# A change to a kernel

A Trainium2 kernel in raw Bass. Each change is traced through the code before it is run; then its result is given, and at the end why.

## The inputs

From the reference program:

~~~python
D_MODEL = 1024
BATCH = 1
SEQ = 256
DEPTH = 2
HEAD_DIM = 64
N_HEADS = D_MODEL // HEAD_DIM
D_FF = 4 * D_MODEL
DECAY_LORA = 64
AAA_LORA = 64
GATE_LORA = 160
N_SHIFT_MIX = 6
BLOCK_Q = 128
N_A_LAYERS = DEPTH // 2
N_B_LAYERS = DEPTH - N_A_LAYERS
NORM_EPS = 1e-6
GN_EPS = 64e-5
N_MIXERS = 2
NEG = -1e30
D_FF_2 = 4 * D_MODEL
RET_HEADS = 4
RET_DK = D_MODEL // RET_HEADS
RET_DV = 2 * RET_DK
RET_CHUNK = 128
RET_THETA = 10000.0
RET_IN = 2 * RET_HEADS * RET_DK + 2 * RET_HEADS * RET_DV
MOBA_HEADS = 8
MOBA_DH = D_MODEL // MOBA_HEADS
MOBA_BLOCK = 256
MOBA_TOPK = 3
MOBA_QCHUNK = 8
ROPE_THETA = 500000.0
ROPE_DIM = MOBA_DH // 4
MOBA_IN = 3 * MOBA_HEADS * MOBA_DH
_drawn_inputs = setup_inputs
def setup_inputs(seed=0):
    out = dict(first_inputs(seed))
    for name, value in second_inputs(seed + 1).items():
        if name != "x":
            out[name + "_2"] = value
    return out
def setup_inputs(seed=0):
    import zlib
    import numpy as np
    out = dict(_drawn_inputs(seed))
    spreads = {}
    factors = {'rwkv_w1': 8.0,
     'rwkv_w2': 8.0,
     'rwkv_a0': 2.977,
     'rwkv_a1': 3.052,
     'rwkv_a2': 3.171,
     'rwkv_k_k': 4.025,
     'rwkv_lnx_w': 2.787,
     'rwkv_lnx_b': 5.155,
     'kv_norm_g': 2.99,
     'k_norm_g': 5.84,
     'attn_norm_g': 5.918,
     'q_norm_g': 6.089,
     'ln_mlp_post_1_2': 2.787,
     'ln_mix_post_1_2': 2.904}
    for name, (base, spread) in spreads.items():
        noise = np.random.default_rng([zlib.crc32(name.encode()), seed]).standard_normal(out[name].shape)
        drawn = base * np.exp(spread * noise) if base else spread * noise
        out[name] = __import__('jax').numpy.asarray(drawn.astype(out[name].dtype))
    for name, factor in factors.items():
        out[name] = (out[name] * factor).astype(out[name].dtype)
    return out
~~~

## The kernel

This version passes the check below. Parts that the changes do not touch are left out, as marked.

~~~python
from contextlib import ExitStack
import numpy as np
import concourse.bass as bass
from concourse import mybir
F32 = mybir.dt.float32
F32R = mybir.dt.float32r
ACT = mybir.ActivationFunctionType
ALU = mybir.AluOpType
AXX = mybir.AxisListType.X
P = 128
D = 1024
T = 256
FF = 4096
MT = T // P
KT = D // P
RAW_RING, SPLIT_RING = 4, 2
UK, UN = 4, 512
NH = 16
HD = 64
LORA, GATE = 64, 160
RET_H, RET_DV = 4, 512
MOBA_H, MOBA_D = 8, 128
ROPE = 32
# ... lines 24 to 50 left out
U0, CHUNK0, READ_COUNT, UNITS = plan()
# ... lines 52 to 123 left out
def build(nc, a, out):
    with ExitStack() as ctx:
        def sb(name, shape, dt=F32):
            return ctx.enter_context(nc.sbuf_tensor(name, shape, dt))
        def sem(name):
            return ctx.enter_context(nc.semaphore(name))
        X = sb("X", [P, MT, D])
        raw = sb("raw", [P, RAW_RING, UK, UN])
        whi = sb("whi", [P, SPLIT_RING, UK, UN], F32R)
        wlo = sb("wlo", [P, SPLIT_RING, UK, UN], F32R)
# ... lines 134 to 145 left out
        psum = [ctx.enter_context(nc.psum_tensor(f"bank{i}", [P, 512], F32)) for i in range(8)]
# ... lines 147 to 157 left out
        def bank_kt(b):
            return psum[b][:, :].rearrange("p (a t) -> p a t", a=2)
        norm_ss = small[:, 18:22].rearrange("p (m n) -> p m n", m=2)
        norm_ms, norm_rstd = small[:, 2:4], small[:, 4:6]
        norm_sd = small[:, 6:8]
        post_ss = small[:, 8:12].rearrange("p (m n) -> p m n", m=2)
        post_ms, post_sd, post_rstd = small[:, 12:14], small[:, 14:16], small[:, 16:18]
        eps_col = small[:, 22:23]
        norm_v, norm_w = small[:, 24:26], small[:, 26:28]
        bonus = small[:, 32:64]
        state_scale = small[:, 64:72]
# ... lines 169 to 174 stand in the diff
        XM = [at(6144, KT, T), at(4096, KT, T)]
        XA = at(14592, KT, T)
        w1s, a1s, g1s = at(8192, KT, LORA), at(8704, KT, LORA), at(9216, KT, GATE)
        w2s, a2s, g2a, g2b = at(10496, D), at(11520, D), at(12544, D), at(13568, D)
        QUARTER = GATE - P
        rT, kT, V, G = at(14592, KT, T), at(16640, KT, T), at(18688, MT, D), at(20736, MT, D)
# ... lines 181 to 205 left out
        ones, mids = at(24064, P), small[:, 104:120].unsqueeze(2)
        SPREAD = at(23040, KT, P)
        fK, fKP, fV, fQ = at(0, KT, T), at(8240, NH, T), at(12336, MT, D), at(14384, KT, T)
        fSQ, negc, frn = at(16432, KT, T), at(18480, T), at(18736, T)
        fQ2 = [fQ, fSQ]
        wf, fz, fl = at(18992, KT, NH), at(19120, T), at(19376, T)
        fc, fbias = at(19632, T), at(7600, 1)
        fL, fE, fPT = at(19888, 2, 384), at(20656, 2, 384), at(21424, 2, 384)
        fO, fCAUSAL = at(22192, MT, D), at(7200, 384)
# ... lines 215 to 220 left out
        POST = at(20224, 2, D)
        PTMP = at(22272, 2, MT, UN)
        mQ, mCOS, mSIN, mSWAP, mCAUSAL = at(0, KT, T), at(2048, T), at(2304, T), at(2560, ROPE), at(2592, 384)
        mTMP, mTMP2 = at(2976, 2, T), at(3488, 2, T)
        mK, mV = at(7168, KT, T), at(9216, MT, D)
        mRB = at(4000, T)
# ... lines 227 to 235 stand in the diff
        post_in, out_done = sem("post_in"), sem("out_done")
        ss_done, ms_done, sd_done, rstd_done, xn_ready = (sem(n) for n in (
            "ss_done", "ms_done", "sd_done", "rstd_done", "xn_ready"))
        xn_act = sem("xn_act")
        turned, turned_hi, turned_lo, hT_ready = sem("turned"), sem("turned_hi"), sem("turned_lo"), sem("hT_ready")
        residual, eps_ready = sem("residual"), sem("eps_ready")
        row_ready, half_done = sem("row_ready"), sem("half_done")
        pss_done, pms_done, psd_done, ptmp_done = (sem(n) for n in (
            "pss_done", "pms_done", "psd_done", "ptmp_done"))
        up_done, up_low, up_sum, square_done, h_hi, h_lo = (sem(n) for n in (
            "up_done", "up_low", "up_sum", "square_done", "h_hi", "h_lo"))
        dve_step, pool_step = sem("dve_step"), sem("pool_step")
        first_mixed, first_hi, first_lo, mixed, mix_hi, mix_lo, lora1, lora1_act, lora2, lora2_read = (sem(n) for n in (
            "first_mixed", "first_hi", "first_lo", "mixed", "mix_hi", "mix_lo", "lora1", "lora1_act", "lora2", "lora2_read"))
        lw_ready, centred, exps_ready, sq_ready, sums_ready, sums_ms, sums_sd, rn_ready, rn_spread, spread_read = (
            sem(n) for n in ("lw_ready", "centred", "exps_ready", "sq_ready", "sums_ready", "sums_ms", "sums_sd",
                             "rn_ready", "rn_spread", "spread_read"))
        bonus_prod, bonus_sum, bonus_read, prepared, rho_ready, scale_ready = (sem(n) for n in (
            "bonus_prod", "bonus_sum", "bonus_read", "prepared", "rho_ready", "scale_ready"))
        pair_prod, pair_masked, half_prod, half_ready, inv_prod, inv_doubled, step_prod, doubled = (sem(n) for n in (
            "pair_prod", "pair_masked", "half_prod", "half_ready", "inv_prod", "inv_doubled", "step_prod", "doubled"))
        first_masked, level_masked, bonus_copied, bonus_turned = (sem(n) for n in (
            "first_masked", "level_masked", "bonus_copied", "bonus_turned"))
        beta_prod, beta_ready, turn_prod, ti_ready, tt_ready, corner_prod, corner_ready, p1_prod, p1_ready, \
            t12_prod, t12_ready, t22_ready = (sem(n) for n in (
                "beta_prod", "beta_ready", "turn_prod", "ti_ready", "tt_ready", "corner_prod",
                "corner_ready", "p1_prod", "p1_ready", "t12_prod", "t12_ready", "t22_ready"))
        rhs_prod, rhs_ready, sa_prod, sa_ready, y_prod, y_ready, keys_turned, keys_ready, state_prod, \
            state_ready = (sem(n) for n in (
                "rhs_prod", "rhs_ready", "sa_prod", "sa_ready", "y_prod", "y_ready",
                "keys_turned", "keys_ready", "state_prod", "state_ready"))
        kappa_ready, cleared = sem("kappa_ready"), sem("cleared")
        y_centred, y_squared, gn_ms, gn_sd, y_done, gate_ready = (sem(n) for n in (
            "y_centred", "y_squared", "gn_ms", "gn_sd", "y_done", "gate_ready"))
        wf_hi, wf_lo, f_prod, f_z, f_abs, f_ln, negc_ready, zeroed, bias_in = (sem(n) for n in (
            "wf_hi", "wf_lo", "f_prod", "f_z", "f_abs", "f_ln", "negc_ready", "zeroed", "bias_in"))
        logits, masked, maxed, expd, e_turned, pt_ready, av_prod, att_out = (sem(n) for n in (
            "logits", "masked", "maxed", "expd", "e_turned", "pt_ready", "av_prod", "att_out"))
        rope_swapped, rope_cos, roped = sem("rope_swapped"), sem("rope_cos"), sem("roped")
        rotated, scores, decayed, ret_prod, ret_ss, ret_ms, ret_sd, ret_out = (sem(n) for n in (
            "rotated", "scores", "decayed", "ret_prod", "ret_ss", "ret_ms", "ret_sd", "ret_out"))
        block = ctx.enter_context(nc.Block())
        def raw_full(u):
            return 16 * (u // RAW_RING + 1)
        @block.sync
        def _(sp):
            def load_unit(name, u, row):
                if u >= RAW_RING:
                    sp.wait_ge(lo_done, u - RAW_RING + 1)
                sp.dma_start(raw[:, u % RAW_RING].rearrange("p k n -> p (k n)"), a["w_" + name][row])\
                    .then_inc(raw_landed[u % RAW_RING], 16)
            for q in range(4):
                m, f = q % 2, q // 2
                sp.dma_start(X[:, m, f * UN:(f + 1) * UN], a["x"][:, m, f * UN:(f + 1) * UN]).then_inc(x_in[q], 16)
# ... lines 290 to 321 left out
            for i in range(4):
                m, h = i // 2, i % 2
                sp.wait_ge(residual, 28 + i + 1)
                sp.dma_start(out[0, m * P:(m + 1) * P, h * UN:(h + 1) * UN], X[:, m, h * UN:(h + 1) * UN])\
# ... lines 326 to 328 left out
        def _(act):
            done = [0]
            def hi_unit(u):
                act.wait_ge(raw_landed[u % RAW_RING], raw_full(u))
# ... lines 333 to 338 stand in the diff
                    done[0] += 1
            def square(name, q):
                n, m, f = NORM0[TI[name]], q % 2, q // 2
                if RESIDUALS[name]:
                    act.wait_ge(residual, RESIDUALS[name])
                else:
                    act.wait_ge(x_in[q], 16)
                if q >= 2:
                    act.wait_ge(ss_done, 4 * n + q - 1)
                act.activation(JUNK[:, m], X[:, m, f * UN:(f + 1) * UN], ACT.Square,
                               accum_out=norm_ss[:, m, f:f + 1]).then_inc(ss_done, 1)
            def root(name):
# ... lines 351 to 358 stand in the diff
                    s = slice(f * UN, (f + 1) * UN)
                    act.activation(XN[:, 1, s], X[:, 1, s], ACT.Copy, scale=norm_rstd[:, 1:2]).then_inc(xn_act, 1)
            def fetch(func, i=0):
                act.activation(small[:, i:i + 1], eps_col, func)
            def turn_hi(name, banks=None):
                i = TI[name]
                _, g, kt, _, half = TURNS[i]
                for b in banks or range(kt // 2):
# ... lines 367 to 370 left out
                    if g is None:
                        x = turn_slot(name, b)
                        act.activation(XH[:, x:x + 2], src, ACT.Copy).then_inc(turned_hi, 1)
# ... lines 374 to 378 left out
            def read_chunk(name, n, put, ahead=False):
                g, kt = CHUNK0[name] + n, dict((q[0], q[1]) for q in GEMMS)[name]
                ue = U0[name] + (n + 1) * kt // UK
                hi_upto(ue + 1)
                act.wait_ge(unit_used, ue)
                if ahead:
                    hi_upto(ue + 2)
                for j in range(2):
                    put(n, j, psum[(g % 2) * 2 + j]).then_inc(acc_read["act"], 1)
# ... lines 388 to 402 left out
            def by_token(dst, func=ACT.Copy):
                return lambda n, j, b: act.activation(dst[:, j, n * UN:(n + 1) * UN], b[:, :], func,
                                                      scale=norm_rstd[:, j:j + 1])
            def mlp(i, after):
                b, name, t0 = U0[f"mlp{i}"], f"mlp{i}", 4 * MLP_STEPS * i
                def low_half(t):
                    if t % 4 < 3:
                        act.wait_ge(up_done, (t0 + t) // 4 * 3 + t % 4 + 1)
                    else:
                        act.wait_ge(unit_used, b + (t - 3 if t > 3 else 2))
                    if t0 + t >= 4:
                        act.wait_ge(up_sum, t0 + t - 3)
                    act.activation(UPL[:, t % 4], psum[up_bank(t)][:, T:2 * T], ACT.Copy).then_inc(up_low, 1)
                def hidden_hi(t):
                    act.wait_ge(square_done, t0 + t + 1)
                    act.activation(XH[:, KT + t % 8], HID[:, t % 4], ACT.Copy).then_inc(h_hi, 1)
# ... lines 419 to 435 left out
                hi_upto(b + MLP_UNITS)
                if after:
                    hi_upto(b + MLP_UNITS + 1)
# ... lines 439 to 459 stand in the diff
                act.wait_ge(sums_ms, i + 1)
                r = rn if i == 0 else frn
                act.activation(r, r, ACT.Sqrt).then_inc(sums_sd, 1)
            def attention(a0, heads, L, E, PT, name):
                for h in range(heads + 1):
                    if h < heads:
                        act.wait_ge(maxed, a0 + h + 1)
                        if h >= 2:
                            act.wait_ge(e_turned, a0 + h - 1)
                        for m in range(MT):
                            c0, c1 = (0, P) if m == 0 else (P, 3 * P)
                            ins = act.activation(E[:, h % 2, c0:c1], L[:, h % 2, c0:c1], ACT.Exp,
                                                 bias=att_nmax[:, h % 4, m:m + 1],
                                                 accum_out=att_sum[:, h % 16, m:m + 1])
                        ins.then_inc(expd, 1)
                    if h >= 1:
                        g = h - 1
                        act.wait_ge(e_turned, a0 + g + 1)
                        if g >= 2:
                            act.wait_ge(av_prod, a0 + g - 1)
# ... lines 480 to 485 stand in the diff
                for j in range(2):
                    k = 2 * b + j
                    ins = act.activation(hT[:, k], bank_kt(4 + b)[:, j], ACT.Copy, scale=gain("rwkv_norm_g", k))
                ins.then_inc(hT_ready, 1)
            def first_to_hi(b):
# ... lines 491 to 497 stand in the diff
            hi_upto(2)
            for b in range(1, 4):
                first_to_hi(b)
            def mix_to_hi(order, half):
                act.wait_ge(mixed, order)
                act.activation(XH[:, half * KT:(half + 1) * KT], XM[order % 2], ACT.Copy).then_inc(mix_hi, 1)
# ... lines 504 to 516 left out
            def low_rank_out(q, dst, bias):
                for b in range(4):
                    act.wait_ge(lora2, 4 * q + b + 1)
                    for j in range(2):
                        ins = act.activation(dst[:, 2 * b + j], bank_kt(4 + b)[:, j], ACT.Sigmoid,
                                             bias=gain(bias, 2 * b + j))
# ... lines 523 to 531 left out
            act.activation(lwT, sT, ACT.Copy, scale=-float(np.exp(-0.5))).then_inc(lw_ready, 1)
# ... lines 533 to 541 left out
            act.activation(E2, Lx, ACT.Exp, scale=-1.0).then_inc(exps_ready, 1)
# ... lines 543 to 685 left out
            def head_sums_of_squares(h):
                for m in range(MT):
# ... lines 688 to 690 left out
                    act.activation(JUNK[:, m], psum[RET_BANK[h] + m][:, :], ACT.Square,
                                   accum_out=ret_sums[:, 2 * h + m:2 * h + m + 1]).then_inc(ret_ss, 1)
# ... lines 693 to 754 left out
        def _(dve):
            done = [0]
            steps = [0]
            def step(ins):
                steps[0] += 1
                ins.then_inc(dve_step, 1)
                dve.wait_ge(dve_step, steps[0])
            def lo_unit(u):
# ... lines 763 to 768 stand in the diff
                    done[0] += 1
            def stats(name):
                n = NORM0[TI[name]]
                dve.wait_ge(ss_done, 4 * (n + 1))
                step(dve.tensor_tensor(norm_ms, norm_ss[:, :, 0], norm_ss[:, :, 1], ALU.add))
                last = dve.tensor_scalar(norm_v, norm_ms, 1.0 / D, NORM_EPS, ALU.mult, ALU.add)
# ... lines 775 to 779 left out
                if name in ("mlp0", "mlp1"):
                    last = dve.reciprocal(norm_w, norm_v)
                elif name in ("mlp2", "mlp3"):
                    last = dve.scalar_tensor_tensor(norm_w, norm_v, NORM_EPS, norm_v, ALU.mult, ALU.mult)
                else:
                    if name == "kv":
                        dve.tensor_scalar(norm_w, norm_v, HD * NORM_EPS, None, ALU.mult)
                    dve.wait_ge(sd_done, ROOTS[name] + 1)
                    last = dve.reciprocal(norm_rstd, norm_sd)
# ... lines 789 to 794 stand in the diff
                    dve.tensor_scalar(XN[:, 0, s], X[:, 0, s], norm_rstd[:, 0:1], None, ALU.mult).then_inc(xn_ready, 1)
            def turn_lo(name, banks=None):
                i = TI[name]
                _, g, kt, _, half = TURNS[i]
                for b in banks or range(kt // 2):
                    dve.wait_ge(turned_hi, SPLIT0[i] + b + 1)
                    src = bank_kt(turn_bank(name, b))
# ... lines 802 to 810 left out
            def residual_chunks(name, after):
                for n in range(2):
                    g = CHUNK0[name] + n
                    ue = U0[name] + 3 + n
# ... lines 815 to 817 left out
                    dve.wait_ge(unit_used, ue)
                    for m in range(MT):
                        x = X[:, m, n * UN:(n + 1) * UN]
                        dve.tensor_tensor(x, x, psum[(g % 2) * 2 + m][:, :], ALU.add).then_inc(residual, 1)
            def mlp(i, after):
# ... lines 823 to 850 left out
                if after:
                    for n in range(2):
# ... lines 853 to 855 left out
                        dve.wait_ge(unit_used, b + MLP_UNITS - 1 + n)
                        for m in range(MT):
                            x = X[:, m, n * UN:(n + 1) * UN]
                            dve.scalar_tensor_tensor(x, psum[2 + 2 * n + m][:, :], norm_w[:, m:m + 1], x,
                                                     ALU.mult, ALU.add).then_inc(residual, 1)
                    lo_upto(b + MLP_UNITS + 2)
                    turn_lo(after, (2, 3))
# ... lines 863 to 888 stand in the diff
                dve.tensor_scalar(r, psum[bank][:, 0:T], scale, eps, ALU.mult, ALU.add).then_inc(sums_ms, 1)
            def head_inverses(i):
                r = rn if i == 0 else frn
                dve.wait_ge(sums_sd, i + 1)
                if i == 0:
                    step(dve.tensor_scalar(r, r, 1e-12, None, ALU.max))
                dve.reciprocal(r, r).then_inc(rn_ready, 1)
            def head_sums(i, scale, eps):
                head_means(i, scale, eps)
                head_inverses(i)
            def att_norm(a0, g, dh, O):
                per = 512 // (MT * dh)
                h0, h1 = g * per, (g + 1) * per
                dve.wait_ge(expd, a0 + h1)
                s = att_sum[:, h0:h1]
                step(dve.reciprocal(s, s))
                dve.wait_ge(av_prod, a0 + h1)
# ... lines 906 to 911 left out
            def attention(a0, heads, scale, L, CAUSAL, dh, O, name):
                per = 512 // (MT * dh)
                for h in range(heads + 4):
                    if h < heads:
                        dve.wait_ge(logits, a0 + h + 1)
                        if h >= 2:
                            dve.wait_ge(expd, a0 + h - 1)
                        dve.scalar_tensor_tensor(L[:, h % 2], psum[h % 2][:, 0:384], scale, CAUSAL,
                                                 ALU.mult, ALU.add).then_inc(masked, 1)
                        dve.wait_ge(masked, a0 + h + 1)
                        for m in range(MT):
                            c0, c1 = (0, P) if m == 0 else (P, 3 * P)
                            ins = dve.tensor_reduce(att_nmax[:, h % 4, m:m + 1], L[:, h % 2, c0:c1], AXX, ALU.max,
                                                    negate=True)
                        ins.then_inc(maxed, 1)
                    g = h - 4
                    if 0 <= g < heads - 1 and g % per == per - 1:
                        att_norm(a0, g // per, dh, O)
                turn_lo(name, (0, 1))
                att_norm(a0, 3, dh, O)
                lo_upto(U0[name] + 2)
                turn_lo(name, (2, 3))
            dve.memset(eps_col, NORM_EPS).then_inc(eps_ready, 1)
# ... lines 935 to 941 left out
            def mix(order, mu):
                mix_tiles(order, mu, range(KT)).then_inc(mixed, 1)
            def mix_to_lo(j, order, half):
                dve.wait_ge(mix_hi, j)
                s = slice(half * KT, (half + 1) * KT)
                dve.tensor_tensor(XL[:, s], XM[order % 2], XH[:, s].bitcast(F32), ALU.subtract).then_inc(mix_lo, 1)
            def first_to_lo(b):
                dve.wait_ge(first_hi, b + 1)
                s = slice(2 * b, 2 * b + 2)
                dve.tensor_tensor(XL[:, s], XM[0][:, s], XH[:, s].bitcast(F32), ALU.subtract).then_inc(first_lo, 1)
            for b in range(4):
                s = slice(2 * b, 2 * b + 2)
                dve.wait_ge(hT_ready, b + 1)
                dve.tensor_tensor(xxT[:, s, 1:T], hT[:, s, 0:T - 1], hT[:, s, 1:T], ALU.subtract)
# ... lines 956 to 962 stand in the diff
                    lo_upto(2)
                    first_to_lo(2)
            first_to_lo(3)
# ... lines 966 to 980 left out
            dve.wait_ge(acc_read["act"], READ_COUNT[CHUNK0["k"] + 1][1])
# ... lines 982 to 1000 left out
            dve.tensor_tensor(Lx, Lx, mids.broadcast_to((P, 2 * KT, LW)), ALU.subtract).then_inc(centred, 1)
# ... lines 1002 to 1004 left out
            for b in range(4):
                dve.wait_ge(rn_spread, b + 1)
                dve.tensor_tensor(kkT[:, b:KT:4], KKR[:, b:KT:4], bank_kt(4 + b), ALU.mult).then_inc(spread_read, 1)
# ... lines 1008 to 1160 left out
            dve.tensor_tensor(WFL, wf.rearrange("p k n -> p (k n)"), WFH.bitcast(F32), ALU.subtract).then_inc(wf_lo, 1)
# ... lines 1162 to 1164 left out
            lo_upto(U0["fq"] + 4)
            def normed_keys(b):
                dve.wait_ge(rn_spread, 4 + b + 1)
                for f in range(2):
# ... lines 1169 to 1180 stand in the diff
            normed_keys(1)
            lo_upto(U0["fv"] + 1)
            normed_keys(2)
            normed_keys(3)
            lo_upto(U0["fv"] + 2)
# ... lines 1186 to 1188 left out
            step(dve.tensor_copy(fc[0:NH, :], psum[5][0:NH, T:2 * T]))
            step(dve.tensor_tensor(fz[0:NH, :], psum[5][0:NH, 0:T], fc[0:NH, :], ALU.add))
            step(dve.tensor_tensor(fz[0:NH, :], psum[6][0:NH, 0:T], fz[0:NH, :], ALU.mult))
            dve.tensor_scalar(fz[0:NH, :], fz[0:NH, :], fbias[0:NH, :], None, ALU.add).then_inc(f_z, 1)
            dve.wait_ge(f_z, 1)
            dve.scalar_tensor_tensor(fl[0:NH, :], fz[0:NH, :], -1.0, fz[0:NH, :], ALU.mult, ALU.max)\
                .then_inc(f_abs, 1)
            lo_upto(U0["fv"] + 3)
            head_inverses(2)
            dve.wait_ge(f_ln, 1)
            step(dve.scalar_tensor_tensor(fz[0:NH, :], fz[0:NH, :], 0.0, fl[0:NH, :], ALU.min, ALU.subtract))
            step(dve.memset(fl, 1.0))
            step(dve.tensor_tensor_scan(fc[0:NH, :], fl[0:NH, :], fz[0:NH, :], 0.0, ALU.mult, ALU.add))
# ... lines 1202 to 1209 stand in the diff
            lo_upto(U0["mlp1"] + 2)
            turn_lo("mlp1", (2, 3))
            mlp(1, "ret")
            stats("ret")
# ... lines 1214 to 1217 left out
            step(dve.tensor_tensor(rSIN, psum[6][:, 0:T], rSIN, ALU.mult))
            cos2 = rCOS.unsqueeze(1).broadcast_to((P, 2, T))
            sin2 = rSIN.unsqueeze(1).broadcast_to((P, 2, T))
            for i, (name, dst) in enumerate((("rq", rQ), ("rk", rK))):
                for n in range(2):
                    g = CHUNK0[name] + n
                    ue = U0[name] + 2 * (n + 1)
                    lo_upto(ue + 1)
                    dve.wait_ge(unit_used, ue)
                    for j in range(2):
# ... lines 1228 to 1231 left out
                        ins.then_inc(acc_read["dve"], 1)
                        dve.wait_ge(acc_read["dve"], READ_COUNT[g][1] - 1 + j)
                        dve.tensor_tensor(dst[:, h, 0], rA[s][:, 0], rB[s][:, 1], ALU.subtract)
                        dve.tensor_tensor(dst[:, h, 1], rB[s][:, 0], rA[s][:, 1], ALU.add).then_inc(rotated, 1)
# ... lines 1236 to 1245 left out
            def head_mean(h):
                dve.wait_ge(ret_ss, 2 * h + 2)
                q = ret_sums[:, 2 * h:2 * h + 2]
                dve.tensor_scalar(q, q, 1.0 / RET_DV, NORM_EPS, ALU.mult, ALU.add).then_inc(ret_ms, 1)
            def head_norm(h):
# ... lines 1251 to 1253 left out
                dve.wait_ge(acc_read["act"], READ_COUNT[CHUNK0["rg"] + h][1])
# ... lines 1255 to 1296 left out
            def read_scaled(name, dst, n):
                g, ue = CHUNK0[name] + n, U0[name] + 2 * (n + 1)
# ... lines 1299 to 1333 left out
        def _(pool):
# ... lines 1335 to 1350 left out
            def gate(r):
# ... lines 1352 to 1363 left out
                pool.tensor_tensor(w, w, LNROW[:, 1, cols], ALU.add).then_inc(pool_step, 1)
# ... lines 1365 to 1373 left out
            pool.wait_ge(lo_done, U0["rwo"])
# ... lines 1375 to 1385 left out
            pool.dma_start(fbias[0:NH, :], a["f_bias"]).then_inc(fox_in, 16)
            pool.dma_start(fCAUSAL, a["causal"]).then_inc(fox_in, 16)
            pool.dma_start(SPREAD.rearrange("p k f -> p (k f)"), a["head_spread"]).then_inc(spread_in, 16)
            pool.memset(fKP, 0.0).then_inc(zeroed, 1)
            pool.wait_ge(zeroed, 1)
            pool.wait_ge(negc_ready, 1)
# ... lines 1392 to 1399 stand in the diff
            for n, dst in (("ret_decay", at(0, RET_H * T)), ("ret_cos", rCOS), ("ret_sin", rSIN)):
                pool.dma_start(dst, a[n]).then_inc(ret_in, 16)
            for i in range(2):
# ... lines 1403 to 1411 left out
        def _(pe):
# ... lines 1413 to 1455 left out
            def chunk(name, n, form, half=0, kts=KT, ready=None, by_rows=False, mids=()):
                g = CHUNK0[name] + n
                if g >= 2 and READ_COUNT[g - 2][0] != "sum":
                    who, c = READ_COUNT[g - 2]
                    pe.wait_ge(acc_read[who], c)
                for kg in range(kts // UK):
                    u = U0[name] + n * (kts // UK) + kg
                    for first_kt, work in mids:
                        if first_kt == kg * UK:
                            work()
                    pe.wait_ge(lo_done, u + 1)
                    s = u % SPLIT_RING
                    for k in range(UK):
                        kt = kg * UK + k
                        if ready is not None and n == 0 and kt % 2 == 0:
                            ready(kt // 2)
                        for first_kt, work in mids:
                            if kt == first_kt and k:
                                work()
                        if by_rows and kg == kts // UK - 1:
                            break
                        first, last = kt == 0, kt == kts - 1
                        x = (half * KT + kt) % (2 * KT)
                        if form == "token":
                            for m in range(MT):
                                ins = passes(psum[(g % 2) * 2 + m][:, :], (XH, XL), (whi, wlo),
                                             (slice(None), x, slice(m * P, (m + 1) * P)),
                                             (slice(None), s, k), first, last)
                        else:
                            for f in range(UK):
                                o = psum[(g % 2) * 2 + f // 2][:, (f % 2) * T:(f % 2 + 1) * T]
                                ins = passes(o, (whi, wlo), (XH, XL),
                                             (slice(None), s, k, slice(f * P, (f + 1) * P)),
                                             (slice(None), x), first and f % 2 == 0, last and f % 2 == 1)
                    if by_rows and kg == kts // UK - 1:
                        for m in range(MT):
                            for k in range(UK):
                                x = (half * KT + kg * UK + k) % (2 * KT)
                                ins = passes(psum[(g % 2) * 2 + m][:, :], (XH, XL), (whi, wlo),
                                             (slice(None), x, slice(m * P, (m + 1) * P)),
                                             (slice(None), s, k), False, k == UK - 1)
                            if m == 0:
                                ins.then_inc(half_done, 1)
                    ins.then_inc(unit_used, 1)
# ... lines 1500 to 1505 left out
            def mlp(i, after):
                b, name, t0 = U0[f"mlp{i}"], f"mlp{i}", 4 * MLP_STEPS * i
                def up(u, j, kg):
# ... lines 1509 to 1529 left out
                    ins.then_inc(unit_used, 1)
                def down(u, n, j):
                    pe.wait_ge(lo_done, u + 1)
# ... lines 1533 to 1536 left out
                    for q in range(UK * MT):
# ... lines 1538 to 1543 left out
                        if by_rows and q == UK - 1:
                            ins.then_inc(half_done, 1)
                    ins.then_inc(unit_used, 1)
# ... lines 1547 to 1555 left out
            def head_sums(i, sq):
# ... lines 1557 to 1566 left out
                ins.then_inc(sums_ready, 1)
            def head_spread(i, r):
                pe.wait_ge(rn_ready, i + 1)
                pe.wait_ge(spread_in, 16 if i == 0 else 32)
                for p in range(KT):
                    q, j = p // 4, p % 4
                    rows = slice(32 * j, 32 * j + 32)
                    ins = pe.matmul(psum[4 + j][:, q * T:(q + 1) * T], (SPREAD if i else SPREAD0)[rows, p], r[rows],
# ... lines 1575 to 1596 stand in the diff
                        for s in range(3):
                            ins = pe.transpose(psum[2 + g % 2][:, s * P:(s + 1) * P], E[:, g % 2, s * P:(s + 1) * P],
                                               ident[:, :])
                        ins.then_inc(e_turned, 1)
                    if h == heads + 1:
                        pe.wait_ge(att_out, a0 // 4 + 2)
                        turn(name, O, (0, 1))
                    g = h - 3
                    if g >= 0:
                        pe.wait_ge(pt_ready, a0 + g + 1)
                        if g % per == 0 and g // per >= 2:
                            pe.wait_ge(att_out, a0 // 4 + g // per - 1)
                        o = psum[6 + (g // per) % 2][:, (g % per) * MT * dh:(g % per + 1) * MT * dh]
                        v = V_[:, :, g * dh:(g + 1) * dh]
                        pt = PT[:, g % 2]
                        pe.matmul(o[:, 0:dh], pt[:, 0:P], v[:, 0], start=(g % per == 0), stop=False)
                        pe.matmul(o[:, dh:2 * dh], pt[:, P:2 * P], v[:, 0], start=False, stop=False)
                        pe.matmul(o[:, dh:2 * dh], pt[:, 2 * P:3 * P], v[:, 1], start=False,
                                  stop=(g % per == per - 1)).then_inc(av_prod, 1)
            def att_last(a0, name, O):
                def ahead():
                    pe.wait_ge(att_out, a0 // 4 + 3)
                    turn(name, O, (2,))
                    pe.wait_ge(att_out, a0 // 4 + 4)
# ... lines 1621 to 1638 left out
            chunk("k", 0, "feature", 0, ready=lambda b: pe.wait_ge(first_lo, b + 1))
# ... lines 1640 to 1883 left out
            def both_columns(name, ready, ahead, after=None):
                for kg in range(2):
                    for n in range(2):
                        g, u = CHUNK0[name] + n, U0[name] + 2 * kg + n
                        if kg == 0:
                            pe.wait_ge(acc_read["act"], READ_COUNT[g - 2][1])
                        pe.wait_ge(lo_done, u + 1)
                        by_rows = after is None and kg == 1 and n == 1
                        for q in range(UK * MT):
# ... lines 1893 to 1903 left out
                            if by_rows and q == UK - 1:
                                ins.then_inc(half_done, 1)
                        ins.then_inc(unit_used, 1)
# ... lines 1907 to 1913 left out
            chunk("fq", 0, "feature", 1, ready=lambda b: pe.wait_ge(turned_lo, SPLIT0[TI["fo"]]),
                  mids=((4, lambda: head_sums(1, fSQ)),))
            chunk("fq", 1, "feature", 1, mids=((2, lambda: head_spread(1, frn)),))
            def query_sums_and_forget():
                pe.wait_ge(spread_read, 8)
# ... lines 1919 to 1921 left out
                for k in range(KT):
                    cols = slice(k * NH, (k + 1) * NH)
                    pe.matmul(psum[5][0:NH, :], WFH[:, cols], XHL[:, k].rearrange("p h t -> p (h t)"), start=(k == 0),
                              stop=False)
                    pe.matmul(psum[5][0:NH, 0:T], WFL[:, cols], XH[:, k], start=False, stop=(k == KT - 1))
                spread_row(norm_rstd, 6, 0, NH).then_inc(f_prod, 1)
            def query_spread():
# ... lines 1929 to 1939 stand in the diff
                pe.wait_ge(rstd_done, NORM0[TI["ret"]] + 1)
                spread_row(norm_rstd, 6, 0, P).then_inc(row_ready, 1)
            chunk("rq", 0, "feature", ready=split_ready("ret", False), mids=((6, ret_row),))
            chunk("rq", 1, "feature")
            for n in range(2):
                chunk("rk", n, "feature")
            for n in range(4):
                chunk("rv", n, "token")
# ... lines 1948 to 1996 left out
            def rope_swap(i, name, src):
                pe.wait_ge(acc_read["dve"], READ_COUNT[CHUNK0[name] + 1][1])
                pe.wait_ge(moba_in, 16 * 4)
                for b in range(4):
                    if i:
                        pe.wait_ge(roped, b + 1)
# ... lines 2003 to 2006 left out
            chunk("mq", 0, "feature", ready=split_ready("moba"))
# ... lines 2008 to 2010 left out
            chunk("mq", 1, "feature", mids=((2, moba_row),))
            chunk("mk", 0, "feature")
            rope_swap(0, "mq", mQ)
# ... lines 2014 to 2023 stand in the diff
def pack(w):
    k, n = w.shape
    return w.reshape(k // 512, UK, P, n // UN, UN).transpose(3, 0, 2, 1, 4).reshape(-1, P, UK * UN)
def pack_mlp(w_in, w_out):
# ... lines 2028 to 2035 left out
def laid_out(i):
# ... lines 2037 to 2055 left out
    ret, mo = f["w_in_0_2"], f["w_in_1_2"]
# ... lines 2057 to 2078 left out
~~~

## The check

Each version is built for the chip and then run in the instruction-level simulator with its race detector on. The run must end, and the outputs must be finite and agree with the reference within bounds. A version can fail by a data race, a semaphore race, a deadlock, NaN or inf, wrong values, a read of memory that it has not written, or a refusal by the build. The simulator fills memory that was never written with NaN and refuses most reads of bytes that still belong to an earlier tile.

## Change 1, to the kernel above

~~~diff
--- before.py
+++ after.py
@@ -169,6 +169,8 @@
         gn_mean, gn_var = small[:, 72:80], small[:, 88:96]
         XN, JUNK = at(4096, MT, D), at(6144, 2, UN)
         UPL, UPZ, HID = at(8240, 4, T), at(9264, 2, T), at(9776, 4, T)
+        def squares_order(i):
+            return ((0, 0), (0, 1), (1, 0), (1, 1)) if i in (0, 3) else ((0, 0), (1, 0), (0, 1), (1, 1))
         def up_bank(t):
             return (0, 1, 2, 3)[t] if t < 4 else (0, 1, 6, 7)[t % 4]
         hT, xxT = at(0, KT, T), at(2048, KT, T)
@@ -227,9 +229,10 @@
         mL, mE, mPT = at(11264, 2, 384), at(12032, 2, 384), at(12800, 2, 384)
         mO = at(13568, MT, D)
         raw_landed = [sem(f"raw_landed{i}") for i in range(RAW_RING)]
+        hi_half = sem("hi_half")
         hi_done, lo_done, unit_used = sem("hi_done"), sem("lo_done"), sem("unit_used")
         acc_read = {"act": sem("acc_read_act"), "dve": sem("acc_read_dve")}
-        spread_in = sem("spread_in")
+        spread_in, odd_read = sem("spread_in"), sem("odd_read")
         x_in = [sem(f"x_in{i}") for i in range(4)]
         ident_in, const_in, vecs_in, lora_in = sem("ident_in"), sem("const_in"), sem("vecs_in"), sem("lora_in")
         lnrow_in, fox_in, ret_in, moba_in = sem("lnrow_in"), sem("fox_in"), sem("ret_in"), sem("moba_in")
@@ -333,6 +336,15 @@
                 if u >= SPLIT_RING:
                     act.wait_ge(unit_used, u - SPLIT_RING + 1)
                 act.activation(whi[:, u % SPLIT_RING], raw[:, u % RAW_RING], ACT.Copy).then_inc(hi_done, 1)
+            def hi_halves(u):
+                act.wait_ge(raw_landed[u % RAW_RING], raw_full(u))
+                if u >= SPLIT_RING:
+                    act.wait_ge(unit_used, u - SPLIT_RING + 1)
+                for e in range(2):
+                    s = slice(e * UK // 2, (e + 1) * UK // 2)
+                    act.activation(whi[:, u % SPLIT_RING, s], raw[:, u % RAW_RING, s], ACT.Copy)\
+                        .then_inc(hi_done if e else hi_half, 1)
+                done[0] += 1
             def hi_upto(n):
                 while done[0] < min(n, UNITS):
                     hi_unit(done[0])
@@ -351,8 +363,11 @@
                 act.wait_ge(ms_done, ROOTS[name] + 1)
                 act.activation(norm_sd, norm_v, ACT.Sqrt).then_inc(sd_done, 1)
             def norm_first():
-                for q in range(4):
+                for q in (0, 1):
                     square("rwkv", q)
+                act.wait_ge(x_in[3], 16)
+                act.activation(XM[0][:, 4:6].rearrange("p k t -> p (k t)"), X[:, 1, UN:D], ACT.Square,
+                               accum_out=norm_ss[:, 1, 1:2]).then_inc(ss_done, 1)
                 root("rwkv")
                 act.wait_ge(rstd_done, 1)
                 for f in range(2):
@@ -439,21 +454,26 @@
                     turn_hi(after, (0, 1))
                     hi_upto(b + MLP_UNITS + 2)
             def post_norm(i, u_of, bank0):
-                for n in range(2):
-                    hi_upto(u_of(n) + 1)
-                    for m in range(MT):
-                        if n == 0 or m:
-                            act.wait_ge(unit_used, u_of(n))
-                        else:
-                            act.wait_ge(half_done, i + 1)
-                        if n:
-                            act.wait_ge(pss_done, 4 * i + m + 1)
-                        act.activation(JUNK[:, m], psum[bank0 + 2 * n + m][:, :], ACT.Square,
-                                       accum_out=post_ss[:, m, n:n + 1]).then_inc(pss_done, 1)
-                        if n:
-                            act.wait_ge(pms_done, 2 * i + m + 1)
-                            act.activation(post_sd[:, m:m + 1], post_ms[:, m:m + 1], ACT.Sqrt, scale=1.0 / D,
-                                           bias=norm_w[:, m:m + 1] if i % 2 else eps_col).then_inc(psd_done, 1)
+                order = squares_order(i)
+                hi_upto(u_of(0) + 1)
+                for q, (n, m) in enumerate(order):
+                    if (q == 2 if i == 0 else q == 0) and i < 3:
+                        hi_upto(u_of(1))
+                        hi_halves(u_of(1))
+                    if m == 0 and n:
+                        act.wait_ge(half_done, i + 1)
+                    else:
+                        act.wait_ge(unit_used, u_of(n))
+                    if i in (1, 2) and (n, m) == (0, 0):
+                        act.wait_ge(ptmp_done, 4 * i + 1)
+                    if n:
+                        act.wait_ge(pss_done, 4 * i + order.index((0, m)) + 1)
+                    act.activation(JUNK[:, m], psum[bank0 + 2 * n + m][:, :], ACT.Square,
+                                   accum_out=post_ss[:, m, n:n + 1]).then_inc(pss_done, 1)
+                    if n:
+                        act.wait_ge(pms_done, 2 * i + m + 1)
+                        act.activation(post_sd[:, m:m + 1], post_ms[:, m:m + 1], ACT.Sqrt, scale=1.0 / D,
+                                       bias=norm_w[:, m:m + 1] if i % 2 else eps_col).then_inc(psd_done, 1)
             def head_squares(i, src):
                 act.activation(KKSQ if i == 0 else fSQ, src, ACT.Square).then_inc(sq_ready, 1)
             def head_roots(i):
@@ -480,6 +500,7 @@
                         act.activation(PT[:, g % 2], psum[2 + g % 2][:, 0:384], ACT.Copy).then_inc(pt_ready, 1)
             act.wait_ge(vecs_in, 16)
             act.wait_ge(eps_ready, 1)
+            fetch(ACT.Sqrt)
             norm_first()
             def first_turned(b):
                 act.wait_ge(turned, b + 1)
@@ -491,7 +512,7 @@
                 act.wait_ge(first_mixed, b + 1)
                 act.activation(XH[:, 2 * b:2 * b + 2], XM[0][:, 2 * b:2 * b + 2], ACT.Copy).then_inc(first_hi, 1)
             first_turned(0)
-            hi_upto(1)
+            hi_halves(0)
             first_to_hi(0)
             for b in range(1, 4):
                 first_turned(b)
@@ -763,6 +784,14 @@
                 dve.wait_ge(hi_done, u + 1)
                 dve.tensor_tensor(wlo[:, u % SPLIT_RING], raw[:, u % RAW_RING],
                                   whi[:, u % SPLIT_RING].bitcast(F32), ALU.subtract).then_inc(lo_done, 1)
+            def lo_halves(i, u):
+                for e in range(2):
+                    s = slice(e * UK // 2, (e + 1) * UK // 2)
+                    dve.wait_ge(hi_done if e else hi_half, u + 1 if e else i)
+                    ins = dve.tensor_tensor(wlo[:, u % SPLIT_RING, s], raw[:, u % RAW_RING, s],
+                                            whi[:, u % SPLIT_RING, s].bitcast(F32), ALU.subtract)
+                ins.then_inc(lo_done, 1)
+                done[0] += 1
             def lo_upto(n):
                 while done[0] < min(n, UNITS):
                     lo_unit(done[0])
@@ -789,6 +818,9 @@
                 last.then_inc(rstd_done, 1)
                 dve.wait_ge(rstd_done, n + 1)
             def norm_first():
+                dve.wait_ge(x_in[2], 16)
+                step(dve.tensor_tensor(XN[:, 0, UN:D], X[:, 0, UN:D], X[:, 0, UN:D], ALU.mult))
+                dve.tensor_reduce(norm_ss[:, 0, 1:2], XN[:, 0, UN:D], AXX, ALU.add).then_inc(ss_done, 1)
                 stats("rwkv")
                 for f in range(2):
                     s = slice(f * UN, (f + 1) * UN)
@@ -863,26 +895,34 @@
             def post_norm(i, ue, bank0, row):
                 if i % 2 == 0:
                     dve.wait_ge(post_in, 16 * (i + 2))
+                order = squares_order(i)
                 def gained(n, m):
-                    dve.wait_ge(pss_done, 4 * i + 2 * n + m + 1)
+                    if i in (1, 2) and n == 0 and m == 0:
+                        dve.wait_ge(unit_used, ue - 1)
+                    else:
+                        dve.wait_ge(pss_done, 4 * i + order.index((n, m)) + 1)
                     dve.tensor_tensor(PTMP[:, n, m], psum[bank0 + 2 * n + m][:, :], POST[:, row, n * UN:(n + 1) * UN],
                                       ALU.mult).then_inc(ptmp_done, 1)
                 lo_upto(ue)
                 gained(0, 0)
-                gained(0, 1)
-                lo_upto(ue + 1)
+                if i in (0, 3):
+                    gained(0, 1)
+                if i < 3:
+                    lo_halves(i + 2, ue)
                 for m in range(MT):
-                    dve.wait_ge(pss_done, 4 * i + 3 + m)
+                    dve.wait_ge(pss_done, 4 * i + order.index((1, m)) + 1)
                     dve.tensor_tensor(post_ms[:, m:m + 1], post_ss[:, m, 0:1], post_ss[:, m, 1:2], ALU.add)\
                         .then_inc(pms_done, 1)
                     gained(1, m)
                     dve.wait_ge(psd_done, 2 * i + m + 1)
                     step(dve.reciprocal(post_rstd[:, m:m + 1], post_sd[:, m:m + 1]))
-                    dve.wait_ge(ptmp_done, 4 * i + 3 + m)
+                    dve.wait_ge(ptmp_done, 4 * i + (3 + m if i in (0, 3) else 2 + 2 * m))
                     for n in range(2):
                         x = X[:, m, n * UN:(n + 1) * UN]
                         dve.scalar_tensor_tensor(x, PTMP[:, n, m], post_rstd[:, m:m + 1], x, ALU.mult, ALU.add)\
                             .then_inc(residual, 1)
+                    if m == 0 and i in (1, 2):
+                        gained(0, 1)
             def head_means(i, scale, eps):
                 r, bank = (rn, 2) if i == 0 else (frn, 4)
                 dve.wait_ge(sums_ready, i + 1)
@@ -956,7 +996,7 @@
                 step(dve.tensor_scalar(xxT[:, s, 0:1], hT[:, s, 0:1], -1.0, None, ALU.mult))
                 mix_tiles(0, 2, range(2 * b, 2 * b + 2)).then_inc(first_mixed, 1)
                 if b == 0:
-                    lo_upto(1)
+                    lo_halves(1, 0)
                     first_to_lo(0)
                 if b == 2:
                     first_to_lo(1)
@@ -1169,12 +1209,11 @@
                     s = slice(f * HD, (f + 1) * HD)
                     ins = dve.tensor_tensor(fKP[s, 2 * b + f:NH:8], bank_kt(4 + b)[s], fK[s, b:KT:4], ALU.mult)
                 ins.then_inc(spread_read, 1)
-            def normed_queries(b):
+            def normed_queries(f, b):
                 dve.wait_ge(rn_spread, 8 + b + 1)
-                for f in (1, 0):
-                    s = slice(f * HD, (f + 1) * HD)
-                    ins = dve.tensor_tensor(fQ2[f][s, b:KT:4], bank_kt(4 + b)[s], fQ[s, b:KT:4], ALU.mult)
-                ins.then_inc(spread_read, 1)
+                s = slice(f * HD, (f + 1) * HD)
+                dve.tensor_tensor(fQ2[f][s, b:KT:4], bank_kt(4 + b)[s], fQ[s, b:KT:4], ALU.mult)\
+                    .then_inc(spread_read if f == 0 else odd_read, 1)
             dve.wait_ge(zeroed, 1)
             dve.wait_ge(acc_read["act"], READ_COUNT[CHUNK0["fk"] + 1][1])
             normed_keys(0)
@@ -1202,8 +1241,9 @@
             dve.tensor_scalar(negc[0:NH, :], fc[0:NH, :], -8.0, None, ALU.mult).then_inc(negc_ready, 1)
             lo_upto(U0["fv"] + 4)
             dve.wait_ge(acc_read["act"], READ_COUNT[CHUNK0["fq"] + 1][1])
-            for b in range(4):
-                normed_queries(b)
+            for f in (1, 0):
+                for b in range(4):
+                    normed_queries(f, b)
             lo_upto(U0["fo"] + 1)
             attention(0, NH, 1.0 / 8, fL, fCAUSAL, HD, fO, "fo")
             residual_chunks("fo", "mlp1")
@@ -1392,8 +1432,11 @@
             for f in range(2):
                 pool.dma_start(fKP[HD * (1 - f):HD * (1 - f) + 1, f:NH:2, :], negc[8 * f:8 * f + 8, :])\
                     .then_inc(bias_in, 16)
-            pool.wait_ge(spread_read, 12)
-            for f in range(2):
+            for f in (1, 0):
+                if f:
+                    pool.wait_ge(sums_ready, 3)
+                else:
+                    pool.wait_ge(odd_read, 4)
                 pool.dma_start(fQ2[f][HD * (1 - f):HD * (1 - f) + 1].rearrange("p k t -> p (k t)"), a["ones_row"])\
                     .then_inc(bias_in, 16)
             pool.wait_ge(h_lo, 8 * MLP_STEPS)
@@ -1575,22 +1618,23 @@
                                     start=(q == 0), stop=(q == 1))
                     if q:
                         ins.then_inc(rn_spread, 1)
+            def head_logits(a0, h, q_of, k_of):
+                if h >= 2:
+                    pe.wait_ge(masked, a0 + h - 1)
+                for m in range(MT):
+                    c0, n = (0, P) if m == 0 else (P, T)
+                    ins = pe.matmul(psum[h % 2][:, c0:c0 + n], q_of(h)[:, m * P:(m + 1) * P], k_of(h)[:, 0:n],
+                                    start=(m == 0), stop=(m == 1))
+                ins.then_inc(logits, 1)
             def attention(a0, heads, dh, q_of, k_of, E, PT, V_, name, O):
                 per = 512 // (MT * dh)
-                def head_logits(h):
-                    if h >= 2:
-                        pe.wait_ge(masked, a0 + h - 1)
-                    for m in range(MT):
-                        c0, n = (0, P) if m == 0 else (P, T)
-                        ins = pe.matmul(psum[h % 2][:, c0:c0 + n], q_of(h)[:, m * P:(m + 1) * P], k_of(h)[:, 0:n],
-                                        start=(m == 0), stop=(m == 1))
-                    ins.then_inc(logits, 1)
-                head_logits(0)
                 for h in range(heads + 3):
-                    if h + 1 < heads:
-                        head_logits(h + 1)
+                    if 2 <= h + 1 < heads:
+                        head_logits(a0, h + 1, q_of, k_of)
                     g = h - 1
                     if 0 <= g < heads:
+                        if g == 0:
+                            pe.wait_ge(acc_read["act"], READ_COUNT[CHUNK0["mv" if a0 else "fv"] + 1][1])
                         pe.wait_ge(expd, a0 + g + 1)
                         if g >= 2:
                             pe.wait_ge(pt_ready, a0 + g - 1)
@@ -1929,11 +1973,18 @@
                 pe.wait_ge(f_z, 1)
                 head_spread(2, frn)
             chunk("fv", 0, "token", mids=((4, query_sums_and_forget),))
-            chunk("fv", 1, "token", mids=((1, query_spread),))
-            pe.wait_ge(acc_read["act"], READ_COUNT[CHUNK0["fv"]][1])
-            pe.wait_ge(spread_read, 12)
-            pe.wait_ge(bias_in, 16 * 4)
-            attention(0, NH, HD, lambda h: fQ2[h % 2][:, h // 2], lambda h: fKP[:, h], fE, fPT, fV, "fo", fO)
+            def fox_query(h):
+                return fQ2[h % 2][:, h // 2]
+            def fox_key(h):
+                return fKP[:, h]
+            def first_logits():
+                pe.wait_ge(acc_read["act"], READ_COUNT[CHUNK0["fv"]][1])
+                pe.wait_ge(spread_read, 12)
+                pe.wait_ge(bias_in, 16 * 4)
+                for h in range(2):
+                    head_logits(0, h, fox_query, fox_key)
+            chunk("fv", 1, "token", mids=((1, query_spread), (7, first_logits)))
+            attention(0, NH, HD, fox_query, fox_key, fE, fPT, fV, "fo", fO)
             both_columns("fo", split_ready("fo"), att_last(0, "fo", fO), "mlp1")
             mlp(1, "ret")
             def ret_row():
@@ -2014,10 +2065,17 @@
             chunk("mk", 1, "feature")
             chunk("mv", 0, "token")
             rope_swap(1, "mk", mK)
-            chunk("mv", 1, "token")
-            pe.wait_ge(acc_read["act"], READ_COUNT[CHUNK0["mv"]][1])
-            pe.wait_ge(roped, 8)
-            attention(NH, MOBA_H, MOBA_D, lambda h: mQ[:, h], lambda h: mK[:, h], mE, mPT, mV, "mo", mO)
+            def moba_query(h):
+                return mQ[:, h]
+            def moba_key(h):
+                return mK[:, h]
+            def first_block_logits():
+                pe.wait_ge(acc_read["act"], READ_COUNT[CHUNK0["mv"]][1])
+                pe.wait_ge(roped, 8)
+                for h in range(2):
+                    head_logits(NH, h, moba_query, moba_key)
+            chunk("mv", 1, "token", mids=((7, first_block_logits),))
+            attention(NH, MOBA_H, MOBA_D, moba_query, moba_key, mE, mPT, mV, "mo", mO)
             both_columns("mo", split_ready("mo"), att_last(NH, "mo", mO))
             feed_by_rows("mlp3")
             mlp(3, None)
~~~

### Trace

1. The hunks in order.
 - `squares_order` is a host helper.
 - Semaphores `hi_half` and `odd_read` are new.
 - `hi_halves` (Scalar) and `lo_halves` (Vector) split one unit's whi/wlo work along k.
 - `norm_first`: Scalar squares three quarters, one with scratch `XM[0][:,4:6]`; Vector squares quarter 2 in `XN[:,0,UN:D]`.
 - `post_norm` on both engines: order, JUNK, PTMP, `pss_done`, `ptmp_done`.
 - An early `fetch(ACT.Sqrt)` writes `small[:,0:1]`. Unit 0 goes through the halves.
 - `normed_queries(f, b)` runs all odd heads first; Pool's ones-row waits change.
 - `head_logits` is hoisted, with heads 0 and 1 issued inside the second `fv`/`mv` chunk into banks 0 and 1.

2. `norm_first`. The inputs load as m = q%2, f = q//2, so `x_in[2]` covers X[:,0,512:1024] and `x_in[3]` covers X[:,1,512:1024]. Scalar fills norm_ss[0,0], [1,0], [1,1]; Vector fills [0,1]. All four are written. Two engines raise `ss_done`; can a wait be met by the wrong increments? The wait in `stats` is 4 and only four increments exist by then, so it needs all of them. The wait `4 * n + q - 1` is no longer reached for n = 0, since only q = 0, 1 call `square`. Later norms raise it only after their `residual` wait.

3. Scratch. JUNK is 6144..7168. XM[0][:,4:6] starts at 6144 + 4*256 = 7168 and ends at 7680: no overlap with JUNK. Its next Vector write, the mix, follows `dve.wait_ge(ss_done, 4)`. The shape [P,2,256] flattens to [P,512], matching X's half. The XN scratch is stepped before the reduce, and the reduce itself raises `ss_done`, so the later XN write is ordered too.

4. `fetch(ACT.Sqrt)` comes after `act.wait_ge(eps_ready, 1)`, so eps_col exists. norm_ms begins at column 2, so column 0 serves no printed statistic. Other fetch calls are left out.

5. Halves. `hi_half` counts: unit 0 gives 1, post norms 0, 1, 2 give 2, 3, 4. Waits: `lo_halves(1, 0)`, then `lo_halves(i + 2, ue)` = 2, 3, 4. These agree. The second half waits `hi_done >= u+1`. Does PE see both wlo halves on `lo_done`? The increment sits on the later instruction of Vector's strict FIFO, and the first half is reached the same way as in the loops that increment on their last `ins`. `hi_halves(ue)` waits `unit_used >= ue - 1`, guarding slot ue%2 last used by unit ue-2.

6. Do the unit numbers fit? Vector does `lo_upto(ue)` and then unit ue; Scalar does `hi_upto(u_of(1))` and then unit u_of(1). The old code ended at `lo_upto(ue + 1)` and `hi_upto(u_of(1) + 1)`, so both finish with the same count if u_of(1) = ue. The call sites are left out. The sibling code supports it: `residual_chunks` uses U0+3+n for two columns, and the mlp uses b+MLP_UNITS-1+n. So u_of(0) = ue-1 for i = 1, 2, matching `dve.wait_ge(unit_used, ue - 1)`. The mlp's Scalar side prepares only to b+MLP_UNITS when `after` is None, so unit ue is not yet done.

7. `post_norm`, i = 1. Scalar prepares unit ue, waits unit_used ue-1 and `ptmp_done` 5. Vector: lo_upto(ue), `gained(0,0)` on unit_used ue-1 → ptmp 5, then `lo_halves`, needing Scalar's halves, which come before Scalar's ptmp wait. No cycle. Scalar squares (0,0) → pss 5; (1,0) waits half_done 2 and pss 5, → pss 6. Vector waits 6, raises pms 3; Scalar roots → psd 3. Vector's `gained(1,0)` → ptmp 6, with wait 4+2+0 = 6. Then X for m = 0, and `gained(0,1)` waits 4+2+1 = 7; Scalar's q = 2 supplies 7 → ptmp 7. Scalar's (1,1) waits 4+2+1 = 7, covering JUNK[1], → pss 8. `gained(1,1)` → ptmp 8, wait 4+2+2 = 8. It closes.

8. Bank clash there? Bank (0,0): Vector reads first and Scalar follows `ptmp_done`; every other bank is read by Scalar first, with `pss_done` holding Vector. PE at that time writes the m = 1 bank of column 1, after `half_done`. A PSUM_COLLISION needs the same bank, and none occurs.

9. Post norms 0 and 3: order indexes 0..3 reproduce `2*n+m`, and the ptmp wait is 3+m as before. At i = 0, q = 2, Scalar prepares the remaining units before waiting `half_done`, as it did at n = 1. For i = 3 no unit follows.

10. Residual increments keep m, n order, so the output waits 28+i+1 still name the same X quarters. The POST reload lines are left out; ptmp totals stay at 4 per norm.

11. Queries. Odd pass: fSQ[64:128] from fQ[64:128], raising `odd_read` to 4; even pass: fQ[0:64] in place, raising `spread_read` from 8 to 12. Pool's f = 1 row is partition 0 of fSQ; its last old reader is `head_sums(2, fSQ)`, closed by `sums_ready` 3. Pool's f = 0 row is partition 64 of fQ, read by the odd pass, closed by `odd_read` 4. Partitions with stale values meet fKP's zeros from the memset.

12. First logits at kt = 7 of fv chunk 1 (k = 3, so the inner `kt == first_kt and k` fires once). Banks 0, 1 belonged to fv chunk 0, whose read is awaited; chunk 1 accumulates in the other pair, so its has_written bits, cleared per bank, survive. Deadlock? unit fv+3 must already be split, and Vector's `lo_upto(U0["fv"] + 4)` follows `f_ln` and `negc_ready`, so none of those can depend on the chunk's end. `rn_spread` 12 comes from kt = 1 of the same chunk. Then `lo_upto(fo+1)` needs unit_used fv+3, already raised after kg = 0. Scalar blocks on unit_used fv+4 only after reading chunk 0.

13. In `attention`, h = 0 issues nothing and h = 1 issues head 2, so logits run 0, 1, 2 ... once each. Transposes into banks 2, 3 now wait explicitly for chunk 1's reading. fL (19888..20656) may be written earlier; fc ends at 19888, SPREAD starts at 23040.

14. Moba: the same move waits `roped` 8 inside mv chunk 1. If Vector's or Scalar's rope work waited on the end of that chunk this would lock; those lines are left out. The printed `rope_swap(1, "mk", mK)` precedes the chunk, and nothing printed makes `roped` depend on its end. mL (11264) lies past mV's end.

15. No fault is found on the printed lines. The riskiest new access is Pool's row into fQ partition 64 while queries are read, closed by `pool.wait_ge(odd_read, 4)`; the remaining doubt is the unseen `roped` order. The forecast is a pass.

Verdict before the run: it passes the check (chance of passing: 83 in 100).

### Result

The version passed the check.

## Why change 1 passed

A near version failed with a data race:

~~~text
PsumBankConflict: PSUM bank conflict (core 0): Activation READ(bank2) and the earlier DVE READ(bank2) both use PSUM bank 2, partitions 0-31, and nothing orders them: the earlier instruction is DVE instruction #852 and engine Activation is only synchronized with DVE instructions through #847.
Prior Instruction I-4150 : DVE TensorTensor wait:S[half_done]>=1 out=[dt.float32@arena_set+23296:[[24320, 128], [1, 512]]] in=[dt.float32@bank2_set:[[512, 128], [1, 512]], dt.float32@arena_set+20736:[[24320, 128], [1, 512]]] op=AluOpType.mult  update:S[ptmp_done]++1
[cut]
~~~

From that version to this one:

~~~diff
--- before.py
+++ after.py
@@ -465,4 +465,6 @@
                     else:
                         act.wait_ge(unit_used, u_of(n))
+                    if i in (1, 2) and (n, m) == (0, 0):
+                        act.wait_ge(ptmp_done, 4 * i + 1)
                     if n:
                         act.wait_ge(pss_done, 4 * i + order.index((0, m)) + 1)
@@ -896,10 +898,8 @@
                 order = squares_order(i)
                 def gained(n, m):
-                    if n == 0:
-                        dve.wait_ge(unit_used, ue - (4 if i == 0 else 1))
-                    elif m == 0:
-                        dve.wait_ge(half_done, i + 1)
+                    if i in (1, 2) and n == 0 and m == 0:
+                        dve.wait_ge(unit_used, ue - 1)
                     else:
-                        dve.wait_ge(unit_used, ue)
+                        dve.wait_ge(pss_done, 4 * i + order.index((n, m)) + 1)
                     dve.tensor_tensor(PTMP[:, n, m], psum[bank0 + 2 * n + m][:, :], POST[:, row, n * UN:(n + 1) * UN],
                                       ALU.mult).then_inc(ptmp_done, 1)
@@ -911,8 +911,8 @@
                     lo_halves(i + 2, ue)
                 for m in range(MT):
-                    gained(1, m)
                     dve.wait_ge(pss_done, 4 * i + order.index((1, m)) + 1)
                     dve.tensor_tensor(post_ms[:, m:m + 1], post_ss[:, m, 0:1], post_ss[:, m, 1:2], ALU.add)\
                         .then_inc(pms_done, 1)
+                    gained(1, m)
                     dve.wait_ge(psd_done, 2 * i + m + 1)
                     step(dve.reciprocal(post_rstd[:, m:m + 1], post_sd[:, m:m + 1]))
~~~

The place most easily broken is the set of PSUM banks that both engines read in `post_norm`: Scalar squares `psum[bank0 + 2 * n + m]` and Vector multiplies the same bank into `PTMP`. PE's signals `unit_used` and `half_done` tell both that the bank is full; they do not order the two readers. The PSUM page of the Trainium skill counts a ScalarE read with a VectorE read of one bank and quadrant as a collision.

In this version Vector's `gained` waits `pss_done, 4 * i + order.index((n, m)) + 1`, so it reads after Scalar's square of that bank. The one exception, (0, 0) for i of 1 or 2, goes first on `unit_used, ue - 1`, and Scalar follows through `ptmp_done, 4 * i + 1`.

The near version's `gained` waited only on PE. Its message names a DVE multiply with `wait:S[half_done]>=1` reading bank2 and raising `ptmp_done`: that is `gained(1, 0)` at i = 0, since `half_done` 1 is i + 1. The Activation read of bank2 is likely the `ACT.Square` of the same (n, m), which waited on PE and on Scalar's own `pss_done`, with no wait on this multiply. Moving `gained(1, m)` below the `pss_done` wait and adding the waits orders each pair.

On a chip. No chip run of this version is shown, and a pass in the simulator leaves that open.

The trace in hindsight. The forecast was right. Steps 7 and 8 decided it: they recount `pss_done` 5 to 8 and `ptmp_done` 5 to 8 for i = 1 and name `ptmp_done` for bank (0, 0) and `pss_done` for the others; the near run confirms that risk. Step 15 ranked another access, Pool's row into fQ, as riskiest, though its line does close it.



Step 6 rested on left-out call sites for u_of(1) = ue, and step 14 on left-out rope lines; the pass settles both for the simulator.

To carry over. When Scalar and Vector both read a PSUM bank that PE filled, look for a wait between the two readers in each order of visiting the banks; a shared wait on PE's semaphore does not order them.
